# A change to a kernel

A Trainium2 kernel in raw Bass. Each change is traced through the code before it is run; then its result is given, and at the end why.

## The inputs

From the reference program:

~~~python
D_MODEL = 1024
BATCH = 1
SEQ = 1024
DEPTH = 1
RW_HEAD_DIM = 64
RW_WIDTH = D_MODEL // 2
RW_HEADS = RW_WIDTH // RW_HEAD_DIM
RW_DECAY_RANK = 64
RW_ICLR_RANK = 64
RW_GATE_RANK = 128
RW_GN_EPS = 64e-5
RET_QK_DIM = 64
RET_QK_WIDTH = D_MODEL // 2
RET_HEADS = RET_QK_WIDTH // RET_QK_DIM
RET_V_DIM = 2 * RET_QK_DIM
RET_V_WIDTH = RET_HEADS * RET_V_DIM
RET_CHUNK = 128
ROPE_BASE = 10000.0
RET_GN_EPS = 1e-5
D_FF = 2816
CONV_WIDTH = 3
RMS_EPS = 1e-6
RW_SIZES = (RW_WIDTH, RW_WIDTH, RW_WIDTH, RW_DECAY_RANK, RW_ICLR_RANK, RW_GATE_RANK)
RET_SIZES = (RET_QK_WIDTH, RET_QK_WIDTH, RET_V_WIDTH, RET_V_WIDTH)
RW_COLS = sum(RW_SIZES)
RET_COLS = sum(RET_SIZES)
IN_SIZES = (RW_COLS, RET_COLS, D_MODEL, D_MODEL)
IN_COLS = sum(IN_SIZES)
D_MIX = D_MODEL
D_POOL = D_MIX // 2
POOL_WINDOWS = (2, 4, 8, 16)
N_POOL_GROUPS = len(POOL_WINDOWS)
POOL_GROUP = D_POOL // N_POOL_GROUPS
HEAD_DIM = 64
D_ATTN = D_MIX - D_POOL
N_HEADS = D_ATTN // HEAD_DIM
N_KV_HEADS = 2
def setup_inputs(seed=0):
    out = dict(first_inputs(seed))
    for name, value in second_inputs(seed + 1).items():
        if name != "x":
            out[name + "_2"] = value
    return out
def setup_inputs(seed=0):
    import zlib
    import numpy as np
    out = dict(_drawn_inputs(seed))
    spreads = {}
    factors = {'rw_w2': 8.0, 'rw_lnx_b': 8.0, 'ffn_conv_b': 6.138, 'attn_sinks_2': 8.0}
    for name, (base, spread) in spreads.items():
        noise = np.random.default_rng([zlib.crc32(name.encode()), seed]).standard_normal(out[name].shape)
        drawn = base * np.exp(spread * noise) if base else spread * noise
        out[name] = jnp.asarray(drawn.astype(out[name].dtype))
    for name, factor in factors.items():
        out[name] = (out[name] * factor).astype(out[name].dtype)
    return out
~~~

## The kernel

This version passes the check below. Parts that the changes do not touch are left out, as marked.

~~~python
import itertools
from contextlib import ExitStack
import numpy as np
import concourse.bass as bass
from concourse import mybir
F32 = mybir.dt.float32
F32R = mybir.dt.float32r
I32 = mybir.dt.int32
ALU = mybir.AluOpType
ACT = mybir.ActivationFunctionType
AX_X = mybir.AxisListType.X
P = 128
# ... lines 13 to 19 left out
CH = 64
# ... lines 21 to 78 left out
def build(nc, xt, pos, w, par, mats, ret_tab, att_bias, pool_w, out):
# ... lines 80 to 83 left out
    with ExitStack() as ctx:
# ... lines 85 to 118 left out
        psa = ctx.enter_context(nc.psum_tensor("psa", [P, 2, HALF], F32))
        psb = ctx.enter_context(nc.psum_tensor("psb", [P, 2, HALF], F32))
        bank = [psa[:, 0, :], psa[:, 1, :], psb[:, 0, :], psb[:, 1, :]]
# ... lines 122 to 124 left out
        def sem(name):
            if name not in sems:
                sems[name] = ctx.enter_context(nc.semaphore(name))
            return sems[name]
# ... lines 129 to 144 left out
        ATH, ATL = tiles("rw_ATH", 2, [P, 4, P], F32R), at("rw_ATL", arena + 2 * 4096 + 2048, [P, 4, P], F32R)
# ... lines 146 to 148 left out
        R, K, V, KK, SG, A, CS, E1, EN, G, BON = (
            tiles(f"rw_{n}", 8 + i, [P, T]) for i, n in enumerate("R K V KK SG A CS E1 EN G BON".split()))
        KR = tiles("rw_KR", 19, [P, NB, 2, P])
        TM = tiles("rw_TM", 21, [P, T])
        SC = tiles("rw_SC", 22, [P, 4, 768])
        s_at = arena + 25 * 4096
        VT = at("rw_VT", s_at, [P, 4, CH])
        Z = at("rw_Z", s_at + 1024, [P, 4, P])
# ... lines 157 to 233 left out
        def _(sp):
# ... lines 235 to 266 left out
            sp.wait_ge(sem("tr_act"), 8 * PAIRS)
# ... lines 268 to 375 left out
        def _(pe):
# ... lines 377 to 464 left out
                    mm = pe.matmul(dst, wlo[:, slot, w_cols], rhs_hi(k), start=False, stop=(k == KT - 1))
                return mm
            def norm_factor(acc, rstd, name, adds=KT):
                pe.wait_ge(sem(name + "_added"), adds + 2)
                token_sums(acc).then_inc(sem("norm_tot"), 1)
                pe.wait_ge(sem("norm_exp"), NORM[name] + 1)
                spread(rstd).then_inc(sem("norm_rep"), 1)
            def x_sums():
                pe.wait_ge(sem("a_added"), KT)
                token_sums(pa_acc).then_inc(sem("norm_tot"), 1)
            def x_spread():
                pe.wait_ge(consts_in, 16)
                pe.wait_ge(sem("norm_exp"), NORM["a"] + 1)
                spread(pa_rstd).then_inc(sem("norm_rep"), 1)
            streamed(B_LORA, T_LORA, sem("norm_split"), 0, early=6, at_last=x_sums, at_end=x_spread)
            with pe.Fori(0, PAIRS) as i:
                def later_products():
                    for f in range(LATER):
                        j = 6 + f
                        pe.wait_ge(w_ready, B_RW + RW_B * i + 4 + f + 3)
                        pe.wait_ge(g_free[j % 2], 8 * i + j // 2 + 2)
                        slot, ps = f % 2, psg[j % 2]
                        for half in range(2):
                            cols = slice(half * HALF, (half + 1) * HALF)
                            for k in range(KT):
                                w_cols = slice(k * P, (k + 1) * P)
                                mm = pe.matmul(ps[:, cols], whi[:, slot, w_cols], xhi[:, k, cols],
                                               start=(k == 0), stop=False)
                                if half == 0 and k == 0:
                                    mm.then_inc(w_used, 1)
                                yield
                                pe.matmul(ps[:, cols], whi[:, slot, w_cols], xlo[:, k, cols], start=False, stop=False)
                                yield
                                mm = pe.matmul(ps[:, cols], wlo[:, slot, w_cols], xhi[:, k, cols],
                                               start=False, stop=(k == KT - 1))
                                if half == 1 and k == KT - 1:
                                    mm.then_inc(g_full, 1)
                                yield
                later = later_products()
                def fill(n):
                    for _ in range(n):
                        next(later)
                for j in range(3):
                    product(B_RW + RW_B * i + j, T_RW + j, j % 2, j % 2, 8 * i + 1 + j // 2, x_h, x_l)
                pe.wait_ge(sem("hd_sq"), 2 * i + 1)
                token_sums(TM, True).then_inc(sem("hd_sum"), 1)
                pe.wait_ge(sem("lora_split"), 2)
                for j in range(3, 6):
                    hi, lo = (ta_hi, ta_lo) if j < 5 else (sg_hi, sg_lo)
                    product(B_RW + RW_B * i + 3, T_RW + j, 1, j % 2, 8 * i + 1 + j // 2, lambda k, c, s=hi: s[:, c],
                            lambda k, c, s=lo: s[:, c], kts=1, col=(j - 3) * P, first=(j == 3),
                            other=flat(psb) if j == 4 else None)
                fill(36)
                pe.wait_ge(sem("hd_exp"), 2 * i + 1)
                spread(TM).then_inc(sem("hd_rep"), 1)
                fill(14)
                pe.wait_ge(sem("rk_prod"), i + 1)
                sum_rows(psb, M_BLK, TM).then_inc(sem("bonus_sum"), 1)
                fill(33)
                pe.wait_ge(sem("rw_prep"), i + 1)
                for g in range(GROUPS):
                    if g:
                        pe.wait_ge(sem("y_out"), 8 * i + 2 * g)
                        pe.wait_ge(sem("s_new"), 16 * i + 4 * g)
                        pe.sem_inc(go, 1)
                    for tt in range(2):
                        tl = 2 * g + tt
                        for h in range(2):
                            rows = slice(h * CH, h * CH + CH)
                            kr = KR[rows, tl, :, :].rearrange("p a b -> p (a b)")
                            pe.matmul(bank[2 * tt + h][:, 0:256], KK[rows, tl * P:tl * P + P], kr,
                                      start=True, stop=True)
                            pe.matmul(bank[2 * tt + h][:, 256:512], K[rows, tl * P:tl * P + P], kr,
                                      start=True, stop=True).then_inc(sem("scores"), 1)
                    for tt in range(2):
                        tl = 2 * g + tt
                        pe.wait_ge(sem("sc_out"), 16 * i + 4 * g + tt + 1)
                        pe.matmul(bank[tt][:, 2 * P:3 * P], V[:, tl * P:tl * P + P], m(M_CENT), start=True, stop=True)
                        for j, src in ((0, BE[:, tl * P:tl * P + P]), (1, KE[:, tl * P:tl * P + P]),
                                       (3, KR[:, tl, 0, :])):
# ... lines 545 to 560 stand in the diff
                            pe.wait_ge(sem("m_init"), 4 * i + g + 1)
                            pe.wait_ge(sem("at_hi"), 4 * i + g + 1)
                        else:
                            pe.wait_ge(sem("m_act"), 16 * i + 4 * g + lv - 1)
                            pe.wait_ge(sem("mt_dve"), 20 * i + 5 * g + lv - 1)
                        for q in range(4):
                            mm = pe.matmul(bank[2][:, q * P:q * P + P], ATH[:, q, :], M[:, q, :],
                                           start=True, stop=True)
# ... lines 569 to 574 stand in the diff
                                               start=True, stop=True)
                            mm.then_inc(sem("m_full"), 1)
                        for q in range(4):
                            mm = pe.matmul(bank[0][:, q * P:q * P + P], XM[:, q, :], MT[:, q, :],
                                           start=True, stop=True)
                        mm.then_inc(sem("mt_full"), 1)
                        fill(5)
                    pe.wait_ge(sem("mt_dve"), 20 * i + 5 * g + 5)
                    pe.wait_ge(sem("z_ready"), 4 * i + g + 1)
                    for q in range(4):
                        mm = pe.matmul(bank[3][:, q * P:q * P + P], MT[:, q, :], ZH[:, q, :], start=True, stop=True)
                    mm.then_inc(sem("g0_full"), 1)
                    fill(5)
                    pe.wait_ge(sem("g0_ready"), 4 * i + g + 1)
                    for q in range(4):
                        o = bank[2][:, q * P:q * P + P]
                        pe.matmul(o, ATH[:, q, :], G0[:, q, :], start=True, stop=False)
                        mm = pe.matmul(o, ATL[:, q, :], G0[:, q, :], start=False, stop=True)
                    mm.then_inc(sem("az_full"), 1)
                    fill(5)
                    pe.wait_ge(sem("res_ready"), 4 * i + g + 1)
                    for q in range(4):
                        mm = pe.matmul(bank[2][:, q * P:q * P + P], MT[:, q, :], XM[:, q, :], start=True, stop=True)
                    mm.then_inc(sem("gh_full"), 1)
                    fill(5)
                    pe.wait_ge(sem("gh_ready"), 4 * i + g + 1)
                    for q in range(4):
                        h = q % 2
                        mm = pe.matmul(bank[3][h * CH:h * CH + CH, (q // 2) * 256:(q // 2) * 256 + 256],
                                       GH[:, q, 0:CH], SC[:, q, P:P + 256], start=True, stop=True)
                    mm.then_inc(sem("rp_full"), 1)
                    fill(6)
                    pe.wait_ge(sem("rt_pt"), 4 * i + g + 1)
                    for tt in range(2):
                        psy = bank[0] if tt == 0 else bank[3]
                        for h in range(2):
                            q, rows = 2 * tt + h, slice(h * CH, h * CH + CH)
                            pe.matmul(psy[rows, 0:P], GH[:, q, CH:P], SC[:, q, P:2 * P], start=True, stop=False)
                            pe.matmul(psy[rows, 0:P], VT[:, q, :], SC[:, q, 512:640], start=False, stop=False)
                        for c in range(2):
                            step = 4 * g + 2 * tt + c
                            pss = bank[1 + c]
                            if step >= 2:
                                pe.wait_ge(sem("s_new"), 16 * i + step - 1)
                                pe.sem_inc(go, 1)
                            for h in range(2):
                                q, rows = 2 * tt + h, slice(h * CH, h * CH + CH)
                                pe.matmul(pss[rows, 0:CH], SC[:, q, 256 + c * CH:256 + c * CH + CH],
                                          GH[:, q, CH:P], start=True, stop=False)
                                pe.matmul(pss[rows, 0:CH], SC[:, q, 640 + c * CH:640 + c * CH + CH],
                                          VT[:, q, :], start=False, stop=False)
                            if step >= 1:
                                pe.wait_ge(sem("s_new"), 16 * i + step)
                                pe.sem_inc(go, 1)
                            for h in range(2):
                                rows = slice(h * CH, h * CH + CH)
                                mm = pe.matmul(pss[rows, 0:CH], PT[rows, tt, c * CH:c * CH + CH],
                                               ST[rows, step % 2, :], start=False, stop=True)
                            mm.then_inc(sem("s_full"), 1)
                            for h in range(2):
                                rows = slice(h * CH, h * CH + CH)
                                mm = pe.matmul(psy[rows, c * CH:c * CH + CH], ST[rows, step % 2, :],
                                               RT[rows, tt, c * CH:c * CH + CH], start=False, stop=(c == 1))
                            if c == 1:
                                mm.then_inc(sem("y_full"), 1)
                            if step % 4 == 3:
                                fill(4)
                pe.wait_ge(sem("y_out"), 8 * i + 8)
                fill(13)
                pe.wait_ge(sem("hd_sq"), 2 * i + 2)
                token_sums(TM, True).then_inc(sem("hd_sum"), 1)
                fill(20)
                pe.wait_ge(sem("hd_exp"), 2 * i + 2)
                spread(TM).then_inc(sem("hd_rep"), 1)
                assert next(later, 'none left') == 'none left'
            def branch_products():
                for j in range(KT):
                    pe.wait_ge(w_ready, B_BRW + j + 3)
                    if j:
                        pe.wait_ge(sem("br_free"), j)
# ... lines 655 to 870 left out
            banks = [psg[0][:, 0:HALF], psg[0][:, HALF:T], psg[1][:, 0:HALF], psg[1][:, HALF:T]] + bank
# ... lines 872 to 1051 left out
            def fill(k):
                for _ in range(k):
                    next(later, None)
            fill(7)
            pe.wait_ge(sem("kv_ready"), 1)
            scores(0)
            fill(12)
            for p in range(PAIRS):
                for st in range(4):
# ... lines 1061 to 1063 left out
                    if n == 0:
                        fill(35)
                        turn_values()
                        fill(6)
                        pe.wait_ge(sem("kv_ready"), 2)
                    else:
                        fill(24 if n == 4 * PAIRS - 1 else 10)
# ... lines 1071 to 1077 left out
                    fill(6)
# ... lines 1079 to 1086 left out
                    fill(6 if n == 4 * PAIRS - 3 else 8)
# ... lines 1088 to 1109 left out
        def _(v):
# ... lines 1111 to 1139 left out
            v.memset(SC[:, :, :], 0.0)
# ... lines 1141 to 1190 left out
                v.wait_ge(sem("low_a"), u + 1)
                stt(buf[:, 1:T], pa_tmp[:, u, 0:T - 1], par_col("mu_low", u), buf[:, 1:T], MUL, ADD
                    ).then_inc(sem("low_mix"), 1)
            v.wait_ge(sem("low_hi"), 1)
            tt(ta_lo[:, :], R[:, :], ta_hi[:, :].bitcast(F32), SUB).then_inc(sem("lora_split"), 1)
            v.wait_ge(sem("low_hi"), 2)
            tt(sg_lo[:, :], K[:, :], sg_hi[:, :].bitcast(F32), SUB).then_inc(sem("lora_split"), 1)
            with v.Fori(0, PAIRS) as i:
                v.drain()
                v.tensor_copy(pp[:, 0:10], prm[:, bass.ds(COLS["rw"] + 10 * i, 10)])
                v.drain()
                ts(pp[:, 10:13], pp[:, 0:3], -1.0, 1.0, MUL, ADD)
                ts(pp[:, 13:14], pp[:, 6:7], -1.0, 1.0, MUL, ADD).then_inc(sem("pp_ready"), 1)
                def normed_half(f, half):
                    cols = slice(half * HALF, (half + 1) * HALF)
                    if half == 0:
                        v.wait_ge(sem(f"stored{(f - 1) % 2}"), 80 * i + 16 * ((f - 1) // 2) + 32)
                        v.wait_ge(g_full, T_RW + RW_T * i + 6 + f + 1)
                    mm = tt(stage[:, cols], psg[f % 2][:, cols], factor[:, cols], MUL)
                    if half:
                        mm.then_inc(g_free[f % 2], 1)
                def mixed(j, buf, raw):
                    v.wait_ge(sem("sh_a"), 3 * i + j + 1)
                    stt(buf[:, 1:T], raw[:, 0:T - 1], pp[:, j:j + 1], buf[:, 1:T], MUL, ADD)
                for j, (buf, raw) in enumerate(((R, TM), (K, CS))):
                    v.wait_ge(g_full, RW_T * i + T_RW + j + 1)
                    tt(raw[:, :], psg[j][:, :], factor[:, :], MUL).then_inc(g_free[j], 1)
                    mixed(j, buf, raw)
                v.drain()
                ts(KK[:, :], K[:, :], pp[:, 5:6], None, MUL).then_inc(sem("kk_ready"), 1)
                v.memset(E1[:, :], 1.0)
                v.drain()
                v.memset(E1[:, 0:T:CH], 0.0)
                v.wait_ge(sem("yrw_stored"), 16 * i + 16)
                v.wait_ge(g_full, RW_T * i + T_RW + 3)
                tt(EN[:, :], psg[0][:, :], factor[:, :], MUL).then_inc(g_free[0], 1)
                v.drain()
                v.wait_ge(sem("hd_sum"), 2 * i + 1)
                ts(sm[:, 0:16], psa[:, 0, 0:HALF:CH // 2], 1e-24, None, ALU.max).then_inc(sem("hd_ms"), 1)
                v.wait_ge(g_free[1], 8 * i + 4)
                v.tensor_tensor_scan(CS[:, :], E1[:, :], SG[:, :], 0.0, MUL, ADD)
                v.drain()
                tt(SG[:, :], CS[:, :], SG[:, :], SUB)
                mixed(2, V, EN)
                head_factor(2 * i + 1, first=True)
                v.wait_ge(g_free[0], 8 * i + 5)
                v.wait_ge(g_free[1], 8 * i + 5)
                tt(K[:, :], K[:, :], BON[:, :], MUL)
                v.wait_ge(sem("hd_rep"), 2 * i + 1)
                tt(KK[:, :], KK[:, :], flat(psa), MUL)
                v.drain()
                stt(TM[:, :], R[:, :], pp[:, 7:8], K[:, :], MUL, MUL).then_inc(sem("rk_prod"), 1)
                v.wait_ge(sem("exp_ready"), i + 1)
                tt(KR[:, :, 0, :], KK[:, :].rearrange("p (n c) -> p n c", c=P),
                   SG[:, :].rearrange("p (n c) -> p n c", c=P), MUL)
                tt(KR[:, :, 1, :], R[:, :].rearrange("p (n c) -> p n c", c=P),
                   E1[:, :].rearrange("p (n c) -> p n c", c=P), MUL)
                tt(A[:, :], KK[:, :], A[:, :], MUL)
                v.tensor_copy(ec[:, :], E1[:, CH - 1:T:CH])
                tt(K[:, :], K[:, :], EN[:, :], MUL)
                v.drain()
                tt(KK[:, :], A[:, :], EN[:, :], MUL)
                v.drain()
                def by_chunk(t):
                    return t[:, :].rearrange("p (n c) -> p n c", c=CH)
                ecb = ec[:, :].unsqueeze(2).broadcast_to([P, 16, CH])
                tt(by_chunk(BE), by_chunk(KK), ecb, MUL)
                tt(by_chunk(KE), by_chunk(K), ecb, MUL)
                v.memset(ST[:, 0, :], 0.0)
                v.wait_ge(sem("bonus_sum"), i + 1)
                tt(BON[:, :], flat(psb), V[:, :], MUL).then_inc(sem("rw_prep"), 1)
                for half in range(2):
                    normed_half(0, half)
                for g in range(GROUPS):
                    msk = mat[:, M_STRICT:M_STRICT + 2, :].rearrange("p a b -> p (a b)").unsqueeze(1
                                                                                    ).broadcast_to([P, 2, 256])
                    for q in range(4):
                        v.wait_ge(sem("scores"), 16 * i + 4 * g + q + 1)
                        tt(SC[:, q, :].rearrange("p (a x) -> p a x", a=2)[:, :, 0:256],
                           bank[q].rearrange("p (a x) -> p a x", a=2), msk, MUL).then_inc(sem("sc_out"), 1)
# ... lines 1271 to 1284 stand in the diff
                    tt(M[:, :, :], bank[2].rearrange("p (q c) -> p q c", q=4), many(M_LVL, 4), MUL
                       ).then_inc(sem("m_init"), 1)
                    v.wait_ge(sem("at_hi"), 4 * i + g + 1)
                    tt(ATL[:, :, :], SC[:, :, 0:P], ATH[:, :, :].bitcast(F32), SUB)
                    for lv in range(1, LEVELS):
                        v.wait_ge(sem("x_full"), 24 * i + 6 * g + 1 + lv)
                        tt(XM[:, :, :], bank[2].rearrange("p (q c) -> p q c", q=4), many(M_LVL + lv, 4), MUL
                           ).then_inc(sem("x_out"), 1)
                        if lv in (3, 4):
                            normed_half(2 * g + 1, lv - 3)
                        v.wait_ge(sem("mt_full"), 20 * i + 5 * g + lv)
                        v.tensor_copy(MT[:, :, :], bank[0].rearrange("p (q c) -> p q c", q=4)
                                      ).then_inc(sem("mt_dve"), 1)
                    v.wait_ge(sem("az_full"), 4 * i + g + 1)
                    tt(XM[:, :, :], Z[:, :, :], bank[2].rearrange("p (q c) -> p q c", q=4), SUB
                       ).then_inc(sem("res_ready"), 1)
                    v.wait_ge(sem("gh_full"), 4 * i + g + 1)
                    stt(GH[:, :, :], bank[2].rearrange("p (q c) -> p q c", q=4), -1.0, G0[:, :, :].bitcast(F32),
                        MUL, SUB).then_inc(sem("gh_ready"), 1)
                    if g == 0:
                        tt(by_chunk(DG), id2[:, :].unsqueeze(1).broadcast_to([P, 16, CH]), ecb, MUL)
                        v.drain()
                    v.wait_ge(sem("rp_full"), 4 * i + g + 1)
                    rp = bank[3].rearrange("p (t x) -> p t x", t=2)
                    tt(RT[:, :, :], rp[:, :, 0:P], KR[:, 2 * g:2 * g + 2, 1, :], ADD)
                    tt(PT[:, :, :], rp[:, :, P:2 * P],
                       DG[:, 2 * g * P:2 * g * P + 2 * P].rearrange("p (t x) -> p t x", t=2), ADD
                       ).then_inc(sem("rt_pt"), 1)
                    for half in range(2):
                        normed_half(2 * g + 2, half)
                v.wait_ge(sem("hd_sum"), 2 * i + 2)
                ts(sm[:, 0:16], psa[:, 0, 0:HALF:CH // 2], 1.0 / CH, 64e-5, MUL, ADD).then_inc(sem("hd_ms"), 1)
                head_factor(2 * i + 2)
                tt(YB[:, :], YB[:, :], flat(psa), MUL).then_inc(sem("gn_nrm"), 1)
                v.wait_ge(sem("gn_aff"), i + 1)
                tt(YB[:, :], YB[:, :], BON[:, :], ADD)
                v.drain()
                tt(YB[:, :], YB[:, :], G[:, :], MUL).then_inc(sem("yrw_done"), 1)
                for half in range(2):
                    normed_half(LATER - 1, half)
            def by_token(t):
                return t[:, :].rearrange("p (n c) -> p n c", c=P)
            def psn(ps):
                return ps[:].rearrange("p a (b c) -> p (a b) c", c=P)
            def turned(p, n):
                return rott[:, n:n + 1, :].broadcast_to([P, 2, T])
            def rotate_products(p):
                v.wait_ge(sem("ret_in"), 96 * p + 96)
                tt(rraw[p][:, :, :], rraw[p][:, :, :], turned(p, 1), MUL)
                tt(rswp[1][:, :, :], rswp[1][:, :, :], turned(p, 0), MUL)
            def rotate_sum(p):
                v.drain()
                tt(rraw[p][:, :, :], rraw[p][:, :, :], rswp[1][:, :, :], ADD)
                v.drain()
                tt(by_token(RKD[1]), rraw[p][:, 1, :].rearrange("p (n c) -> p n c", c=P),
                   RTAB[p][:, 3:4, :].broadcast_to([P, NB, P]), MUL).then_inc(sem("rkd"), 1)
            def decay_queries(p):
                tt(by_token(RQD[min(p, 1)]), rraw[p][:, 0, :].rearrange("p (n c) -> p n c", c=P),
                   RTAB[p][:, 2:3, :].broadcast_to([P, NB, P]), MUL).then_inc(sem("rqd"), 1)
            def operand_low(name, n, src, j):
                v.wait_ge(sem("op_high"), SPLIT_BEFORE[name] + n + 1)
                tt(xlo[:, j, :], src, xhi[:, j, :].bitcast(F32), SUB).then_inc(sem("op_split"), 1)
            v.memset(id2[:, :], 1.0)
            v.wait_ge(sem("rot_in"), 64)
            v.wait_ge(sem("ret_in"), 96)
            def yret_low(n):
                operand_low("yret", n, yret[:, MERGE_K[n], :], MERGE_K[n])
            for b in range(2):
                v.wait_ge(sem(f"stored{b}"), 80 * PAIRS + 16)
            for p in range(PAIRS):
                for h in (1, 0):
                    v.wait_ge(sem("rs_full"), 2 * p + h + 1)
                    ps = psn(psa) if h == 0 else psg[1][:, :].rearrange("p (b c) -> p b c", c=P)
                    tt(RP[h][:, :, :], ps, RTAB[p][:, h:h + 1, :].broadcast_to([P, NB, P]), MUL
                       ).then_inc(sem("rs_ready"), 1)
                v.wait_ge(sem("kv_full"), p + 1)
                v.tensor_copy(RS[:, 1, :], psn(psb)[:, 0, :])
                for c in range(1, NB - 1):
                    v.drain()
                    mm = stt(RS[:, c + 1, :], RS[:, c, :], par_col("cdecay", p), psn(psb)[:, c, :], MUL, ADD)
# ... lines 1365 to 1849 left out
        @block.scalar
        def _(s):
            act = s.activation
            SIG, SQ, CP, IDN, SQRT, EXP = ACT.Sigmoid, ACT.Square, ACT.Copy, ACT.Identity, ACT.Sqrt, ACT.Exp
            def root(name):
                s.wait_ge(sem("norm_ms"), NORM[name] + 1)
                act(sm[:, 0:NB], sm[:, 0:NB], SQRT).then_inc(sem("norm_sd"), 1)
            def high(name, src, hi, first, end):
                for j in range(first, end):
                    act(hi[:, j, :], src[:, j, :], CP).then_inc(sem("op_high"), 1)
            s.dma_start(posi[:, :], pos).then_inc(sem("pos_in"), 16)
            s.dma_start(prm[:, :], par).then_inc(sem("pos_in"), 16)
            for j in range(0, KT, 2):
                s.dma_start(xres[:, j:j + 2, :], xt[:, j:j + 2, :]).then_inc(sem(f"x_in{j // 2}"), 16)
            s.dma_start(mat[:, :, :], mats[:, 0:NMAT, :]).then_inc(consts_in, 16)
            s.wait_ge(sem("pos_in"), 32)
            act(pp[:, 10:12], prm[:, COLS["mu_low"]:COLS["mu_low"] + 2], IDN, scale=-1.0, bias=1.0
                ).then_inc(sem("pp_ready"), 1)
            for highs, squares in X_ORDER:
                for j in highs:
                    s.wait_ge(sem(f"x_in{j // 2}"), 16)
                    act(xhi[:, j, :], xres[:, j, :], IDN, scale=par_col("g_mix_pre", j)).then_inc(sem("norm_high"), 1)
                for j in squares:
                    if j >= 2:
                        s.wait_ge(sem("a_added"), max(2, j - 1))
                    act(pa_sq[:, j % 2, :], xres[:, j, :], SQ).then_inc(sem("a_sq"), 1)
            root("a")
            s.wait_ge(sem("pp_ready"), 1)
            for u, buf in enumerate((R, K)):
                s.wait_ge(g_free[u], 2)
                act(buf[:, :], pa_tmp[:, u, :], IDN, scale=pp[:, 10 + u:11 + u]).then_inc(sem("low_a"), 1)
            s.wait_ge(sem("low_mix"), 1)
            act(R[0:CH, :], R[0:CH, :], ACT.Tanh)
            s.wait_ge(sem("low_mix"), 2)
            act(K[:, :], K[:, :], SIG)
            s.drain()
            act(ta_hi[:, :], R[:, :], CP).then_inc(sem("low_hi"), 1)
            act(sg_hi[:, :], K[:, :], CP).then_inc(sem("low_hi"), 1)
            s.wait_ge(sem("angle"), 2)
            act(rot[:, 2, :], rot[:, 0, :], ACT.Sin)
            act(rot[:, 3, :], rot[:, 1, :], ACT.Sin)
            act(rot[:, 0, :], rot[:, 0, :], ACT.Sin, scale=-1.0)
            act(rot[:, 1, :], rot[:, 1, :], ACT.Sin).then_inc(sem("angle"), 1)
            s.wait_ge(sem("angle"), 3)
            for q in range(4):
                s.dma_start(rot_d[:, :, q * QT:(q + 1) * QT], rot[q * 32:q * 32 + 32, :, :]
                            ).then_inc(sem("rot_stored"), 16)
            for b in range(2):
                s.sem_inc(sem(f"stored{b}"), 16)
            s.sem_inc(sem("yrw_stored"), 16)
            s.wait_ge(sem("rot_stored"), 64)
            with s.Fori(0, PAIRS) as i:
                def store_later(f):
                    b = f % 2
                    s.wait_ge(g_free[b], 8 * i + f // 2 + 6)
                    s.dma_start(later_d[bass.ds(LATER * i + f, 1)].rearrange("a p t -> (a p) t"), stage[:, :]
                                ).then_inc(sem(f"stored{b}"), 16)
                def mixed(j, buf, raw):
                    act(buf[:, :], raw[:, :], IDN, scale=pp[:, 10 + j:11 + j]).then_inc(sem("sh_a"), 1)
                s.wait_ge(g_free[0], 8 * i + 3)
                mixed(0, R, TM)
                s.wait_ge(g_free[1], 8 * i + 3)
                mixed(1, K, CS)
                s.wait_ge(sem("kk_ready"), i + 1)
                act(TM[:, :], KK[:, :], SQ).then_inc(sem("hd_sq"), 1)
                s.wait_ge(g_full, RW_T * i + T_RW + 4)
                act(SG[:, :], psg[1][:, :], SIG, bias=pp[:, 3:4]).then_inc(g_free[1], 1)
                s.wait_ge(g_full, RW_T * i + T_RW + 5)
                act(A[:, :], flat(psb), SIG, bias=pp[:, 4:5]).then_inc(g_free[0], 1)
                s.wait_ge(sem("hd_ms"), 2 * i + 1)
                mixed(2, V, EN)
                act(sm[:, 0:16], sm[:, 0:16], SQRT).then_inc(sem("hd_sd"), 1)
                s.drain()
                act(BON[:, :], A[:, :], IDN, scale=pp[:, 6:7], bias=pp[:, 13:14])
                s.wait_ge(g_full, RW_T * i + T_RW + 6)
                act(G[:, :], psg[1][:, :], CP).then_inc(g_free[1], 1)
                s.wait_ge(sem("hd_exp"), 2 * i + 1)
                act(E1[:, :], CS[:, :], EXP, scale=-C0)
                s.wait_ge(sem("yrw_stored"), 16 * i + 16)
                act(EN[:, :], CS[:, :], EXP, scale=C0)
# ... lines 1930 to 1944 stand in the diff
                    for lv in range(1, LEVELS - 1):
                        s.wait_ge(sem("m_full"), 16 * i + 4 * g + lv)
                        act(M[:, :, :], bank[3].rearrange("p (q c) -> p q c", q=4), CP).then_inc(sem("m_act"), 1)
                        if lv == 4:
                            store_later(2 * g + 1)
                    s.wait_ge(sem("g0_full"), 4 * i + g + 1)
                    act(G0[:, :, :], bank[3].rearrange("p (q c) -> p q c", q=4), CP).then_inc(sem("g0_ready"), 1)
                    for t2 in range(2):
                        tl = 2 * g + t2
                        for c in range(2):
                            step = 4 * g + 2 * t2 + c
                            s.wait_ge(sem("s_full"), 16 * i + step + 1)
                            act(ST[:, (step + 1) % 2, :], bank[1 + c][:, 0:CH], CP).then_inc(sem("s_new"), 1)
                        s.wait_ge(sem("y_full"), 8 * i + tl + 1)
                        act(YB[:, tl * P:tl * P + P], (bank[0] if t2 == 0 else bank[3])[:, 0:P], CP
                            ).then_inc(sem("y_out"), 1)
                    store_later(2 * g + 2)
                s.drain()
                act(TM[:, :], YB[:, :], SQ).then_inc(sem("hd_sq"), 1)
                s.wait_ge(sem("hd_ms"), 2 * i + 2)
                act(sm[:, 0:16], sm[:, 0:16], SQRT).then_inc(sem("hd_sd"), 1)
                s.wait_ge(sem("gn_nrm"), i + 1)
                act(YB[:, :], YB[:, :], IDN, scale=pp[:, 8:9], bias=pp[:, 9:10]).then_inc(sem("gn_aff"), 1)
                s.wait_ge(sem("yrw_done"), i + 1)
                s.dma_start(yrw_d[:, bass.ds(i, 1), :].rearrange("p a t -> p (a t)"), YB[:, :]
                            ).then_inc(sem("yrw_stored"), 16)
                store_later(LATER - 1)
            def values(p, h):
                s.wait_ge(sem("rv_tr"), 2 * p + h + 1)
                ps = psb[:].rearrange("p a (b c) -> p (a b) c", c=P)
                if p == 0 and h == 1:
                    ps = psg[1][:, :].rearrange("p (b c) -> p b c", c=P)
                act(RVT[:, h, :, :], ps, CP).then_inc(sem("rv_tm"), 1)
            def keys(p):
                s.wait_ge(sem("rk_tr"), p + 1)
                act(RKT[:, :, :], psb[:].rearrange("p a (b c) -> p (a b) c", c=P), CP).then_inc(sem("rk_tm"), 1)
            def gate_sigmoid(p):
                if p:
                    s.wait_ge(sem("yret_done"), 2 * p)
                s.wait_ge(sem("rg_in"), 16 * p + 16)
                act(RGS[:, :, :], RG[min(p, 1)][:, :, :], SIG).then_inc(sem("rg_sig"), 1)
            def put_branch(j):
                if j > 1:
                    s.wait_ge(sem(f"stored{j % 2}"), 80 * PAIRS + 16 + 16 * (j // 2))
                s.wait_ge(g_full, T_BRW + j + 1)
                act(rstage[:, j % 2, :], psg[0][:, :], CP).then_inc(sem("br_free"), 1)
                s.wait_ge(sem("br_free"), j + 1)
                s.dma_start(later_d[S_BRW + j], rstage[:, j % 2, :]).then_inc(sem(f"stored{j % 2}"), 16)
            def operand_high(src, j):
                act(xhi[:, j, :], src, CP).then_inc(sem("op_high"), 1)
            for h in range(2):
                values(0, h)
            keys(0)
            s.wait_ge(sem("yrw_in"), 16 * (PAIRS - 1))
            for j in range(PAIRS):
                operand_high(yrw[j][:, :], j)
            gate_sigmoid(0)
            def yret_high(n):
                operand_high(yret[:, MERGE_K[n], :], MERGE_K[n])
            for p in range(PAIRS):
                if p == PAIRS - 1:
                    yret_high(0)
                    yret_high(1)
                s.wait_ge(sem("ro_full"), 2 * p + 1)
                act(RE[0][:, :], flat(psb), SQ).then_inc(sem("rgn_sq"), 1)
                put_branch(2 * p)
                s.wait_ge(sem("rgn_ms"), 2 * p + 1)
                act(sm[:, 0:NB], sm[:, 0:NB], SQRT).then_inc(sem("rgn_sd"), 1)
                s.wait_ge(sem("ro_full"), 2 * p + 2)
                act(RE[1][:, :], psg[1][:, :], SQ).then_inc(sem("rgn_sq"), 1)
                put_branch(2 * p + 1)
                if p + 1 < PAIRS:
                    values(p + 1, 0)
                else:
                    s.sem_inc(g_free[0], PAIRS)
                    yret_high(2)
                s.wait_ge(sem("rgn_ms"), 2 * p + 2)
                act(sm[:, NB:2 * NB], sm[:, NB:2 * NB], SQRT).then_inc(sem("rgn_sd"), 1)
                if p + 1 < PAIRS:
                    values(p + 1, 1)
# ... lines 2025 to 2034 left out
            def merged_high(j):
                s.wait_ge(sem("mg_done"), j + 3)
                act(mhi[:, :, j, :], merged[:, :, j, :], CP).then_inc(sem("op_high"), 1)
# ... lines 2038 to 2049 left out
            def evacuate_half(n):
# ... lines 2051 to 2056 left out
                act(oy[:, h, j, :], src, CP).then_inc(g_free[n % 2], 1)
# ... lines 2058 to 2063 left out
            def half_kept(h, j):
                s.wait_ge(sem("norm_split"), KT + h * KT + j + 1)
                act(oh[h][:, j, :], h_sum(h, j), CP)
# ... lines 2067 to 2105 left out
            def hidden_high(half, i, u):
# ... lines 2107 to 2109 left out
                act(fhi[:, u, :], ff[:, bass.ds(2 * i + u, 1), cols].rearrange("p a t -> p (a t)"), CP
                    ).then_inc(sem("f_h"), 1)
            def weights_high(half, i, u):
# ... lines 2113 to 2115 left out
                act(whi[:, u, :], wraw[:, u, :], CP).then_inc(sem("w_high"), 1)
            def copy_out(j):
                act(dy[:, j, 0:HALF], banks[j], CP).then_inc(sem("down_out"), 1)
            banks = [psg[0][:, 0:HALF], psg[0][:, HALF:T], psg[1][:, 0:HALF], psg[1][:, HALF:T]] + bank
# ... lines 2120 to 2149 left out
            def part_high(n):
                k = n % FT
                s.wait_ge(sem("f_used"), n + 1 if n < FT + 2 else max(FT + 2, n + 3 - RING))
                act(part_slot(fhi, fhi_more, n), ff[:, k, HALF:T], CP).then_inc(sem("f_h"), 1)
            def weights_part(n, width):
                s.wait_ge(w_landed[n % 2], 16 * (n // 2) + 16)
                s.wait_ge(w_used, n + 1)
                act(whi[:, n % 2, 0:width], wraw[:, n % 2, 0:width], CP).then_inc(sem("w_high"), 1)
# ... lines 2158 to 2170 left out
            def late_copy(j):
                act(dy[:, j, HALF:T], banks[j], CP).then_inc(sem("down_out"), 1)
            def late_kept(j):
                s.wait_ge(sem("norm_split"), 4 * KT + j + 1)
                act(h2[:, j, HALF:T], h_sum(1, j), CP)
# ... lines 2176 to 2233 left out
            for kv in range(2):
                for h in range(2):
                    mm = act(kd[h * CH:h * CH + CH, kv, P:], kk_f[kv * CH:kv * CH + CH, :], CP)
# ... lines 2237 to 2246 left out
            def cat_high(h, first, end):
                for j in range(first, end):
                    act(xhi[:, j, h * HALF:(h + 1) * HALF], cat[:, j, h * HALF:(h + 1) * HALF], CP
                        ).then_inc(sem("op_high"), 1)
            for n in range(4 * PAIRS):
# ... lines 2252 to 2272 left out
                if n == 0:
                    s.wait_ge(sem("v2_tr"), 1)
                    act(vt2[:, 1:, :], psb[:].rearrange("p a (b c) -> p (a b) c", c=P), CP).then_inc(sem("kv_ready"), 1)
                s.wait_ge(sem("apt_full"), n + 1)
                act(apt[:].rearrange("p a b c -> p (a b c)"), flat(psb), CP).then_inc(sem("apt_ready"), 1)
# ... lines 2278 to 2285 left out
            def last_out(n):
# ... lines 2287 to 2292 left out
                act(y2[:, j, h * HALF:(h + 1) * HALF], src, CP).then_inc(g_free[n // 2 % 2], 1)
# ... lines 2294 to 2320 left out
def constants():
# ... lines 2322 to 2331 left out
    for lv in range(LEVELS):
        low = ((t >> (lv + 1)) == (s >> (lv + 1))) & ((t >> lv) % 2 == 1) & ((s >> lv) % 2 == 0)
        mats[M_LVL + lv] = np.eye(P) - low
        if lv == 0:
# ... lines 2336 to 2443 left out
~~~

## The check

Each version is built for the chip and then run in the instruction-level simulator with its race detector on. The run must end, and the outputs must be finite and agree with the reference within bounds. A version can fail by a data race, a semaphore race, a deadlock, NaN or inf, wrong values, a read of memory that it has not written, or a refusal by the build. The simulator fills memory that was never written with NaN and refuses most reads of bytes that still belong to an earlier tile.

## Change 1, to the kernel above

~~~diff
--- before.py
+++ after.py
@@ -545,16 +545,16 @@
                             mm = pe.transpose(bank[tt][:, j * P:j * P + P], src, m(M_ID))
                         mm.then_inc(sem("tr_full"), 1)
                     fill(6)
+                    pe.wait_ge(sem("tr_act"), 8 * i + 2 * g + 2)
+                    for q in range(4):
+                        mm = pe.matmul(bank[3][:, q * CH:q * CH + CH], SC[:, q, 384:512], VT[:, q, :],
+                                       start=True, stop=True)
+                    mm.then_inc(sem("dv_full"), 1)
+                    fill(5)
                     pe.wait_ge(sem("at_unit"), 4 * i + g + 1)
                     for q in range(4):
                         mm = pe.transpose(bank[2][:, q * P:q * P + P], SC[:, q, 0:P], m(M_ID))
                     mm.then_inc(sem("x_full"), 1)
-                    fill(5)
-                    pe.wait_ge(sem("tr_act"), 8 * i + 2 * g + 2)
-                    for q in range(4):
-                        mm = pe.matmul(bank[1][:, q * CH:q * CH + CH], SC[:, q, 384:512], VT[:, q, :],
-                                       start=True, stop=True)
-                    mm.then_inc(sem("dv_full"), 1)
                     fill(5)
                     for lv in range(1, LEVELS):
                         if lv == 1:
@@ -569,6 +569,8 @@
                         mm.then_inc(sem("x_full"), 1)
                         fill(5)
                         pe.wait_ge(sem("x_out"), 20 * i + 5 * g + lv)
+                        if lv == 1:
+                            pe.wait_ge(sem("z_full"), 4 * i + g + 1)
                         if lv < LEVELS - 1:
                             for q in range(4):
                                 mm = pe.matmul(bank[3][:, q * P:q * P + P], MT[:, q, :], XM[:, q, :],
@@ -1271,14 +1273,13 @@
                     v.drain()
                     tt(SC[:, :, 0:P], SC[:, :, 0:P], many(M_ID, 4), ADD).then_inc(sem("at_unit"), 1)
                     for t2 in range(2):
-                        v.wait_ge(sem("tr_full"), 8 * i + 2 * g + t2 + 1)
+                        v.wait_ge(sem("tr_act"), 8 * i + 2 * g + t2 + 1)
                         for c in range(2):
                             rows = slice(c * CH, c * CH + CH)
-                            mm = v.tensor_copy(
+                            v.tensor_copy(
                                 SC[rows, 2 * t2:2 * t2 + 2, :].rearrange("p h (k x) -> p h k x", k=2)[
                                     :, :, :, 256 + c * CH:256 + c * CH + CH],
                                 bank[t2][rows, 0:256].rearrange("p (k h d) -> p h k d", k=2, h=2))
-                        mm.then_inc(sem("tr_dve"), 1)
                     v.drain()
                     tt(MT[:, :, :], SC[:, :, 0:P], many(M_LOW0T, 4), MUL)
                     v.wait_ge(sem("x_full"), 24 * i + 6 * g + 1)
@@ -1930,15 +1931,15 @@
                 act(SG[:, :], SG[:, :], EXP, scale=-C0).then_inc(sem("exp_ready"), 1)
                 store_later(0)
                 for g in range(GROUPS):
-                    s.wait_ge(sem("at_unit"), 4 * i + g + 1)
-                    act(ATH[:, :, :], SC[:, :, 0:P], CP).then_inc(sem("at_hi"), 1)
                     for t2 in range(2):
-                        s.wait_ge(sem("tr_dve"), 8 * i + 2 * g + t2 + 1)
+                        s.wait_ge(sem("tr_full"), 8 * i + 2 * g + t2 + 1)
                         act(VT[:, 2 * t2:2 * t2 + 2, :], bank[t2][:, 256:384].rearrange("p (h d) -> p h d", h=2), CP)
                         act(Z[:, 2 * t2:2 * t2 + 2, 0:CH], bank[t2][:, 384:512].rearrange("p (h d) -> p h d", h=2), CP
                             ).then_inc(sem("tr_act"), 1)
+                    s.wait_ge(sem("at_unit"), 4 * i + g + 1)
+                    act(ATH[:, :, :], SC[:, :, 0:P], CP).then_inc(sem("at_hi"), 1)
                     s.wait_ge(sem("dv_full"), 4 * i + g + 1)
-                    act(Z[:, :, CH:P], bank[1][:, 0:256].rearrange("p (q d) -> p q d", q=4), CP
+                    act(Z[:, :, CH:P], bank[3][:, 0:256].rearrange("p (q d) -> p q d", q=4), CP
                         ).then_inc(sem("z_full"), 1)
                     s.wait_ge(sem("z_full"), 4 * i + g + 1)
                     act(ZH[:, :, :], Z[:, :, :], CP).then_inc(sem("z_ready"), 1)
~~~

### Trace

1. The hunks, in diff order.
 - PE: the `dv_full` matmuls move ahead of the `at_unit` wait. Their target changes from `bank[1]` to `bank[3][:, 0:256]`.
 - PE level loop: at `lv == 1` a wait on `z_full` at 4i+g+1 is added before the `bank[3]` product.
 - Vector: the copies of `bank[t2][:, 0:256]` into `SC` now wait on `tr_act` instead of `tr_full`. The `tr_dve` increment goes.
 - Scalar: the `VT`/`Z` copies wait on `tr_full` instead of `tr_dve` and move ahead of the `ATH` copy. The `Z[:, :, CH:P]` copy reads `bank[3]`.

2. Facts about `bank[3]` at the head of a group. The score matmuls write `bank[2 * tt + h]` in both halves, so tt=1, h=1 fills all 512 columns of `bank[3]`. Vector reads it at q=3 in `tt(SC[:, q, :]..., bank[q]..., msk, MUL)`, which increments `sc_out` to 16i+4g+4. That instruction writes `SC[:, 3, 0:256]` and `SC[:, 3, 384:640]`.

3. What PE has waited for before the moved block. In the transpose loop it waits `sc_out` >= 16i+4g+tt+1. With i=0, g=0 that is 1 and then 2, covering q=0 and q=1 and freeing `bank[0]` and `bank[1]`. No printed PE line here waits for 3 or 4. In the old order `at_unit` supplied them, because Vector issues that increment after all four mask products and a drain.

4. Does `tr_act` carry the missing order? In the new scalar code `tr_act` follows `s.wait_ge(sem("tr_full"), 8 * i + 2 * g + t2 + 1)`. `tr_full` comes from PE transposes that waited only for `sc_out` 2. The scalar copies read `bank[0]` and `bank[1]`, neither written by Vector here. The old path ran through `tr_dve`, which Vector raised after `at_unit`; both that wait and the `at_unit` wait ahead of it are gone from this path. So `tr_act` = 2 implies `sc_out` >= 2 only.

5. Could `fill(6)` add an order? Its generator waits only at the first step of each f, every 48 steps. Before group 0, 36+14+33 = 83 steps are consumed, and each group consumes 6+5+5+50+5+5+5+6+4 = 91. The total 83+364+33 = 480 matches ten products of 48. The fill therefore covers steps 84-89, 175-180, 266-271 and 357-362. Product starts at 97, 193, 289 and 385 (and 49, 145, 241, 337) fall outside all four. No wait is met inside these fills, and the earlier waits on `g_free` concern values raised before this group's masks.

6. The consequence at i=0, g=0: PE may issue the matmul into `bank[3][:, 0:256]` once `tr_act` is 2, while Vector may still be in q=2 or q=3. The q=3 read of `bank[3]` covers columns 0:256, so the write and read overlap in bytes. The Trainium skill's PSUM page says TensorE and VectorE on one bank and quadrant at once collide, and that guarding must be per bank and quadrant. The same matmuls read `SC[:, q, 384:512]` for q=2 and 3, columns those mask products write, so a second unordered pair exists in SBUF. Middle groups (g=1 waits `sc_out` 5 and 6, q=3 gives 8) and i=3, g=3 (waits 61 and 62, q=3 gives 64) show the same gap.

7. Is timing likely to hide it? After `sc_out` 2 there remain two mask products on Vector, against several PE transposes and four scalar copies. The usual schedule probably has Vector finish first. That is only a duration, not an order, and a detector working from semaphores still sees nothing between the pair.

8. `bank[3]` afterwards. The scalar read of 0:256 raises `z_full`. PE's first later write to `bank[3]` is the `lv == 1` product, which now waits `z_full` 4i+g+1. For lv >= 2 the first wait is inherited by program order. The added guard closes this reuse.

9. `bank[0]` and `bank[1]`. Scalar reads 256:512 first, then Vector reads 0:256 after `tr_act`, so the two readers stay apart. PE next writes `bank[0]` at `lv == 1` after `x_out`, which Vector issues after its copies. `bank[1]` is next written at step 0, after `rt_pt`.

10. `VT` and `Z` are overwritten earlier on Scalar. Previous readers of `VT` are PE matmuls before `y_full`, which Scalar has waited for. The prior `Z` read by Vector precedes `res_ready`, on which PE's later products and hence `y_full` depend. `ATH` still waits `at_unit`, and its previous readers finished before `az_full`. These moves hold.

11. Deadlock check: Vector reaches `at_unit` without needing `tr_act`. PE raises `tr_full` needing `sc_out` 2, Scalar raises `tr_act`, PE raises `dv_full`, Vector raises `at_unit`, PE raises `x_full`, Scalar raises `at_hi` then `z_full`. PE's `m_init` and `z_full` waits both have producers ahead of them. No cycle appears.

12. `sp.wait_ge(sem("tr_act"), 8 * PAIRS)` formerly implied Vector's last `SC` copies. It now implies only Scalar's. What the SP queue does next is left out, so nothing is concluded. Operand shapes are legal: four 64-column fp32 outputs fit one bank.

13. Weighing: the missing order between Vector's q=3 mask product and PE's `dv_full` matmuls in `bank[3]` is met in the first group of the first pair and has no closing line. The `SC` read beside it is the same gap. The forecast is a data race, with some chance that a timing-based detector lets the usual schedule through.

Verdict before the run: it fails with a data race (chance of passing: 14 in 100).

### Result

The version failed with a data race.

~~~text
PsumBankConflict: PSUM bank conflict (core 0): PE WRITE(psb) and the earlier DVE READ(psb) both use PSUM bank 7, partitions 0-31, and nothing orders them: the earlier instruction is DVE instruction #82 and engine PE is only synchronized with DVE instructions through #80.
Prior Instruction I-7184 : DVE TensorTensor wait:S[scores]>=R[DVE_tmp_7095] out=[dt.float32@rw_SC_93_set+2304:[[3072, 128], [384, 2], [1, 256]]] in=[dt.float32@psb_set+512:[[1024, 128], [1, 512]], dt.float32@mat_52_set+384:[[1536, 128], [0, 2], [1, 256]]] op=AluOpType.mult  update:S[sc_out]++1
Current Instruction I-1254 :  PE Matmult wait:S[tr_act]>=R[PE_tmp_917] out=[dt.float32@psb_set+512:[[1024, 128], [1, 64]]] in=[dt.float32@rw_VT_94_set:[[256, 128], [1, 64]], dt.float32@rw_SC_93_set+384:[[3072, 128], [1, 128]]] start_tensor_calc=True stop_tensor_calc=True tile_size=(128, 128) tile_position=(0, 0) 
~~~

## Trying a fix

Steps 3, 4 and 6 found it: the PE Matmult is the `dv_full` product in bank 7, `bank[3]`. DVE #82 is the q=3 mask product, while PE is synchronized only through #80. PE needs `sc_out` at 16i+4g+4, which also covers its `SC` reads.

~~~diff
--- before.py
+++ after.py
@@ -547,4 +547,5 @@
                     fill(6)
                     pe.wait_ge(sem("tr_act"), 8 * i + 2 * g + 2)
+                    pe.wait_ge(sem("sc_out"), 16 * i + 4 * g + 4)
                     for q in range(4):
                         mm = pe.matmul(bank[3][:, q * CH:q * CH + CH], SC[:, q, 384:512], VT[:, q, :],
~~~

The fourth `sc_out` increment of the group follows all four mask products, so both the `bank[3]` write and the `SC` reads gain their order, while the block still runs ahead of `at_unit`. Vector needs only `scores` to reach that count, so no cycle arises. Later reuse of `bank[3]` is held by `z_full`. The remaining risk is a second fault behind the first, likeliest where the left-out SP lines rely on the weaker `tr_act`; this weighs little. Chance of passing: 88 in 100.

The patched version passed the check.

The pass confirms that one wait on `sc_out` at 16i+4g+4 orders both the `bank[3]` write and the `SC` reads. It does not test the hunks singly, and the patched version was not run on a chip. The patch cures the fault. It gives up the overlap of the `dv_full` matmuls with the q=2 and q=3 mask products. The forecast's remark on the SP lines guessed at left-out lines.

## Why change 1 failed

The Trainium skill's PSUM page decides the case: accesses by two engines to one bank and quadrant need an order. Before the change, the `at_unit` wait stood earlier on PE, and `tr_act` ran through Vector's `tr_dve`; both came after all four mask products. By that page, an overlap on a chip raises `PSUM_COLLISION`, and the colliding read mostly returns wrong data. The run does not show whether the two accesses would overlap in time on a chip.

The trace in hindsight. Steps 3 and 4 decided it. Step 2 gives the prior instruction of the message, and step 6 names the pair.

Step 5 recounts correctly: 83+364+33 = 480, with no product start inside the four fills. Step 6's 61 and 62 against 64 also hold for i=3, g=3.

The result settles the doubt in steps 7 and 13 about a timing-based detector: it objected to the missing order. The second unordered pair of step 6, in `SC`, is not named by the message and is ordered by the same wait in the patched version. Step 12 rested on left-out lines and drew nothing.

To carry over. When a matmul group moves ahead of a wait or changes its PSUM bank, list the last reads and writes of that bank on other engines, and the last writes of the group's operands, and check that the waits still before it reach an increment ordered after each of them. Follow a semaphore that a third engine raises back to what its own producers waited for.
